# A change to a kernel

A Trainium2 kernel in raw Bass. Each change is traced through the code before it is run; then its result is given, and at the end why.

## The inputs

From the reference program:

~~~python
D_MODEL = 1024
BATCH = 1
SEQ = 1024
DEPTH = 2
N_MIXERS = 2
N_LRU_LAYERS = (DEPTH + N_MIXERS - 1) // N_MIXERS
N_RWKV_LAYERS = DEPTH // N_MIXERS
D_RNN = 1280
LRU_BLOCKS = 10
LRU_BLOCK = D_RNN // LRU_BLOCKS
CONV_WIDTH = 4
LRU_C = 8.0
LRU_MIN_RAD = 0.9
LRU_MAX_RAD = 0.999
RW_HEAD = 64
RW_HEADS = D_MODEL // RW_HEAD
LORA_DECAY = 64
LORA_AAA = 64
LORA_MV = 32
LORA_GATE = 160
N_SHIFT_MIX = 6
RW_GN_EPS = 64e-5
D_FF = ((8 * D_MODEL // 3 + 255) // 256) * 256
D_PLE = 256
RMS_EPS = 1e-6
_first_inputs = first_inputs
_narrow_inputs = first_inputs
DEPTH_2 = 1
CONV_WIDTH_2 = D_MODEL
CONV_SIZE = 31
SSM_WIDTH = D_MODEL // 2
SSM_GROUP = 16
SSM_GROUPS = SSM_WIDTH // SSM_GROUP
SSM_STATE = 64
DT_MIN = 0.001
DT_MAX = 0.1
LN_EPS = 1e-5
IN_SPLITS = (2 * CONV_WIDTH_2, CONV_WIDTH_2, SSM_WIDTH, SSM_WIDTH, D_MODEL, D_MODEL)
IN_WIDTH = sum(IN_SPLITS)
IN_OFFSETS = [int(v) for v in np.cumsum(IN_SPLITS)[:-1]]
_drawn_inputs = setup_inputs
def setup_inputs(seed=0):
    out = dict(first_inputs(seed))
    for name, value in second_inputs(seed + 1).items():
        if name != "x":
            out[name + "_2"] = value
    return out
def setup_inputs(seed=0):
    import zlib
    import numpy as np
    out = dict(_drawn_inputs(seed))
    spreads = {}
    factors = {'conv_b_2': 5.302,
     'conv_ln_gain_2': 3.648,
     'conv_ln_bias_2': 8.0,
     'ssm_lambda_re_2': 64.0,
     'ssm_lambda_im_2': 40.872,
     'ssm_log_dt_2': 44.208,
     'ssm_b_re_2': 57.296,
     'ssm_b_im_2': 58.672,
     'ssm_c_re_2': 58.928,
     'ssm_c_im_2': 56.64,
     'b_ssm_glu_2': 61.1,
     'post_norm_gain_2': 3.592}
    for name, (base, spread) in spreads.items():
        noise = np.random.default_rng([zlib.crc32(name.encode()), seed]).standard_normal(out[name].shape)
        drawn = base * np.exp(spread * noise) if base else spread * noise
        out[name] = jnp.asarray(drawn.astype(out[name].dtype))
    for name, factor in factors.items():
        out[name] = (out[name] * factor).astype(out[name].dtype)
    return out
~~~

## The kernel

This version passes the check below. Parts that the changes do not touch are left out, as marked.

~~~python
import numpy as np
import concourse.bass as bass
from concourse import mybir
from contextlib import ExitStack
P = 128
T = 1024
HALF = 512
D = 1024
DT = D // P
RNN = 1280
RT = RNN // P
FF = 2816
# ... lines 13 to 21 left out
CHUNK = 64
HEAD = 64
# ... lines 24 to 48 left out
    def at(self, n):
        return self.base + n
# ... lines 51 to 59 left out
def build(nc, A, out, stop=None, start=None):
# ... lines 61 to 64 left out
    with ctx:
# ... lines 66 to 93 left out
            def at(self, name, shape, dt, kib):
                return nc.alloc_sbuf_tensor_at(name, shape, dt, offset=self.base + int(kib * 1024))
# ... lines 96 to 119 left out
        pc = sb("rw_pc", [P, DT, T // CHUNK])
# ... lines 121 to 126 left out
        def after(name, n):
            s = sig(name)
            return s.sem, s.at(n)
        def tick(name, by=1):
            return sig(name).sem, by
# ... lines 132 to 145 left out
        class Flow:
# ... lines 147 to 193 left out
            def hi(self, act, upto):
                while self.next_hi <= min(upto, len(self.strips) - 1):
# ... lines 196 to 201 left out
                    act.activation(self.slot(whi, n), self.raw[n], ACT.Copy).then_inc(*tick("w_hi"))
# ... lines 203 to 213 left out
            def half(self, turn, h):
                return ps[self.bank_of[turn]][:, h, :]
# ... lines 216 to 219 left out
            def out(self, turn):
                return tick(f"ps_out_{self.bank_of[turn]}")
# ... lines 222 to 407 left out
        class FastOperand:
# ... lines 409 to 427 left out
            def high(self, act, i, j):
                act.wait_ge(*{0: after("n_raw", j + 1), 1: after("n_raw", 2 * j + 5), 4: after("n_raw", 2 * j + 6),
                              2: after("n_t", j + 1), 3: after("n_t", 2 * j + 6)}[i])
                act.activation(self.hx[i][:, j, :], self.lr[i][:, j, :], ACT.Copy).then_inc(*tick("n_hi"))
            def high_whole(self, act, i):
                act.wait_ge(*after("n_t", 16 if i == 6 else 20))
                act.activation(self.hx[i][:, :, :], self.lr[i][:, :, :], ACT.Copy).then_inc(*tick("n_hi"))
# ... lines 435 to 500 left out
        class LateOperand(FastOperand):
# ... lines 502 to 507 left out
            def high(self, act, i, j):
                act.wait_ge(*{0: after("n_raw", j + 1), 1: after("n_raw", j + 5), 2: after("n_t", j + 1)}[i])
                act.activation(self.hx[i][:, j, :], self.lr[i][:, j, :], ACT.Copy).then_inc(*tick("n_hi"))
            def high_whole(self, act, i):
                act.wait_ge(*(after("n_raw", 12) if i == 4 else after("n_t", {5: 8, 3: 12, 6: 16}[i])))
                act.activation(self.hx[i][:, :, :], self.lr[i][:, :, :], ACT.Copy).then_inc(*tick("n_hi"))
# ... lines 514 to 548 left out
        class FastFeed:
# ... lines 550 to 585 left out
            def emit(self, block, tail, ahead=3):
                W, X, Z, fast, lr = self.W, self.X, self.Z, self.fast, self.lr
# ... lines 588 to 590 left out
                e, s, hx, lx, units = fast.e, fast.s, fast.hx, fast.lx, fast.units
# ... lines 592 to 652 left out
                def _(act):
# ... lines 654 to 665 left out
                    def high(v, i):
                        act.wait_ge(*after(f"x7_in_{i}", 16 * v))
                        act.activation(part(hx, v, i), part(lr, v, i), ACT.Copy).then_inc(*tick("x7_hi"))
# ... lines 669 to 725 left out
                    act.activation(ph, p, ACT.Copy).then_inc(*tick("p_hi"))
                    W.hi(act, at_proj[1])
                    Z.scalar_norm(act)
# ... lines 729 to 743 left out
                def _(dve):
                    def wide(h):
                        return X.rms[:, h * HALF:(h + 1) * HALF].unsqueeze(1).to_broadcast([P, 2, HALF])
# ... lines 747 to 804 left out
                    def low(v, i):
                        dve.wait_ge(*after("x7_hi", 7 * (v - 1) + i + 1))
                        dve.tensor_tensor(part(lx, v, i), part(lr, v, i), part(hx, v, i).bitcast(fp32), ALU.subtract)\
                           .then_inc(*tick("x7_lo"))
                    X.late(dve, fast)
                    for q in range(count):
# ... lines 811 to 826 left out
                        if not more:
                            dve.wait_ge(*after("w_mm", units[q][2] + 1))
                            Z.low(dve, 0)
                            Z.low(dve, 1)
                            Z.sum(dve, 1)
# ... lines 832 to 844 left out
                        if not more:
                            Z.low(dve, 2)
                            Z.low(dve, 3)
# ... lines 848 to 855 left out
                    for m in range(4, DT):
                        Z.low(dve, m)
                    for m in range(2, DT):
                        Z.sum(dve, m)
                    Z.vector_norm(dve)
                    for m in range(DT):
# ... lines 862 to 866 left out
                        Z.scaled(dve, t, at_gate[m]).then_inc(*W.out(W.turn_of[at_gate[m]]))
# ... lines 868 to 919 left out
        PAIRS = T // (2 * CHUNK)
        QD = dram("rw_arbkv", [PAIRS, P, DT, 5, 2 * CHUNK])
        def by_pair(m, j):
            return QD[:, :, m, j, :].rearrange("c p t -> p c t")
        def in_pairs(x):
            return x.rearrange("p (c t) -> p c t", t=2 * CHUNK)
# ... lines 926 to 933 left out
        class SsmPrepare:
            def __init__(self, W, over_h, at, va, cq, spare):
# ... lines 936 to 947 left out
                self.v = {n: over_h(f"sp_{n}", [P, SQ], fp32, 6 + 16 * f * k) for k, n in enumerate(
# ... lines 949 to 996 left out
            def states_out_of(self, act, c):
# ... lines 998 to 1001 left out
                act.activation(self.two[:, :, :].rearrange("p z n -> p (z n)"), W.flat(turn), ACT.Copy).then_inc(*W.out(turn))
# ... lines 1003 to 1020 left out
            def on_vector(self, dve):
# ... lines 1022 to 1072 left out
                def inputs():
                    def wideh(t):
                        return t.unsqueeze(2).to_broadcast([P, SQ, SSM_H])
# ... lines 1076 to 1098 left out
                def states_in(c):
# ... lines 1100 to 1104 left out
                    pr, pi = (pv[:, z, at, :].unsqueeze(3).to_broadcast(dims) for z in range(2))
                    br, bi = (bb[:, z, at, :].unsqueeze(2).to_broadcast(dims) for z in range(2))
                    cmul(self.va[:, 0, :, :, :], self.va[:, 1, :, :, :], pr, pi, br, bi, t, t)
                    dve.engine_nop().then_inc(*tick("sp_va"))
                def states_out(c):
# ... lines 1110 to 1115 left out
                    pr, pi = (pw[:, z, at, :].unsqueeze(3).to_broadcast(dims) for z in range(2))
                    cr, ci = (bc[:, 2 + z, at, :].unsqueeze(2).to_broadcast(dims) for z in range(2))
# ... lines 1118 to 1123 left out
                def feed(c):
# ... lines 1125 to 1127 left out
                    mul(self.dg[:, :, :], const[0:SSM_H, 0, 0:SSM_H].unsqueeze(1).to_broadcast(dims),
                        self.dd[:, 8 * c:8 * c + 8].unsqueeze(2).to_broadcast(dims))
# ... lines 1130 to 1138 left out
                def turn_table():
                    ch(dve.memset(rot[:, 0, :, 0:1], 1.0))
                    ch(dve.memset(rot[:, 1, :, 0:1], 0.0))
                    for i in range(7):
                        m = 1 << i
                        r = self.tmp[:, 0:SQ * m].rearrange("p (q c) -> p q c", q=SQ)
                        wr, wi = (rp[:, 3 + i, z, :].unsqueeze(2).to_broadcast([P, SQ, m]) for z in range(2))
# ... lines 1146 to 1175 left out
        GATE_AT = (0, 1, 2, 3) + tuple(4 + j for j in GATE_OVER)
        KEPT = [f"op_out_{n}_{z}" for n in ("rr", "ks", "aa", "ab", "vv") for z in range(2)]
        KEPT += ["scan_in_a", "scan_in_b", "sc_const"]
        for name in KEPT:
            sig(name)
# ... lines 1181 to 1187 stand in the diff
                self.level = at("sc_level", [P, 5, CHUNK], fp32, 184.75)
                self.first = at("sc_first", [P, CHUNK], fp32, 96.5)
                self.eye = at("sc_eye", [P, CHUNK], fp32, 97)
# ... lines 1191 to 1201 stand in the diff
            MU = {"r": 0, "w": 1, "k": 2, "v": 3, "a": 4, "g": 5}
            def __init__(self, W, xh, xl, tail, pre, stage, early, late, prepare, last_rv, scan):
                self.W, self.xh, self.xl, self.tail, self.pre, self.stage, self.prepare = W, xh, xl, tail, pre, stage, prepare
                self.last_rv, self.scan = last_rv, scan
                tail.next = self
# ... lines 1207 to 1257 left out
            def part(self, pe, n, turn, tiles, xs, signal):
                self.W.enter(pe, turn)
                for i, (j, (h_, l_)) in enumerate(zip(tiles, xs)):
# ... lines 1261 to 1265 left out
            def side(self, pe, m):
# ... lines 1267 to 1272 left out
                for wp, xp in ((whi, xh), (whi, xl), (wlo, xh)):
                    for h in range(2):
                        for j, t in enumerate(turns):
                            rows = slice(j * HEAD, (j + 1) * HEAD)
# ... lines 1277 to 1281 left out
            def gate_part(self, pe, n, turn, i, signal):
# ... lines 1283 to 1286 left out
                for k, (w, x) in enumerate(products):
# ... lines 1288 to 1292 left out
            def scaled(self, dve, j, moved):
# ... lines 1294 to 1296 left out
                groups = (("w", slice(0, HEAD)), ("a", slice(HEAD, P))) if j == 0 else (("g", slice(0, P)),)
                for i, (name, cols) in enumerate(groups):
                    width = cols.stop - cols.start
                    s = self.mu(name) if moved else self.mu1[:, self.MU[name] * DT:(self.MU[name] + 1) * DT]
                    op = dve.tensor_tensor(w[:, :, cols], w[:, :, cols], s.unsqueeze(2).to_broadcast([P, DT, width]), ALU.mult)
# ... lines 1302 to 1323 left out
            def emit(self, block, last_read):
# ... lines 1325 to 1332 left out
                def by_chunk(x):
                    return x.rearrange("p (c t) -> p c t", t=CHUNK)
# ... lines 1335 to 1356 left out
                def _(sp):
# ... lines 1358 to 1375 left out
                    def store(m):
# ... lines 1377 to 1379 left out
                        for i, (name, j) in enumerate((("ks", 0), ("aa", 2), ("rr", 1), ("ab", 3))):
                            sp.wait_ge(*after("op_q", 4 * m + i + 1))
                            if m == DT - 2:
                                sp.dma_start(scan.ops[:, m, j, :], L[name](z)[:, 0:2 * CHUNK])\
                                  .then_inc(*tick("op_out_rr_0" if name == "rr" else "scan_in_b", 16))
# ... lines 1385 to 1389 left out
                    def store_first_pair(m):
                        for i, (name, j) in enumerate((("ks", 0), ("aa", 2), ("rr", 1), ("ab", 3))):
                            sp.wait_ge(*after("op_q", 4 * m + i + 1))
                            src = r_tile(m) if name == "rr" else L[name](m % 2)
                            sp.dma_start(scan.ops[:, m, j, :], src[:, 0:2 * CHUNK]).then_inc(*tick("scan_in_b", 16))
                    def scan_first():
# ... lines 1396 to 1403 left out
                        for k, name in ((0, "scan_in_a"), (4, "scan_in_b")):
# ... lines 1405 to 1407 left out
                        sp.dma_start(scan.ops[:, DT - 2:DT, 4, :], QD[0, :, DT - 2:DT, 4, :]).then_inc(*tick("scan_in_b", 16))
# ... lines 1409 to 1485 left out
                def _(act):
                    def x_high(z, k, src):
                        act.wait_ge(*x_free(z, k))
                        act.activation(xh[:, k, :], src, ACT.Copy).then_inc(*tick("tm_hi"))
# ... lines 1490 to 1508 left out
                    def hidden(j):
                        p = pre[j % 2]
                        act.wait_ge(*after("lora_pre", j + 1))
                        if j == 0:
                            act.activation(p[0:HEAD, :], p[0:HEAD, :], ACT.Tanh).then_inc(*tick("lora_act"))
# ... lines 1514 to 1516 left out
                        act.activation(hid[j][0], p, ACT.Copy).then_inc(*tick("lora_hi"))
                    def put(key, turn, dst):
# ... lines 1519 to 1522 left out
                        act.activation(stage[j % 3], W.flat(turn), ACT.Copy).then_inc(*W.out(turn))
                        act.wait_ge(*W.freed(turn))
                        act.dma_start(dst, in_pairs(stage[j % 3])).then_inc(*tick(f"tm_out_{j % 3}", 16))
                    def put_gate(j):
# ... lines 1527 to 1530 left out
                        act.activation(gates_kept[j], W.flat(turn), ACT.Copy).then_inc(*W.out(turn))
                    def key_out(m):
# ... lines 1533 to 1540 left out
                        act.activation(L["ks"](z), W.flat(turn), ACT.Copy).then_inc(*W.out(turn))
# ... lines 1542 to 1558 left out
                    def powers(m):
# ... lines 1560 to 1567 left out
                        act.activation(pex[:, z, :, 1:1 + CHUNK], by_chunk(L["ss"](z)), ACT.Exp, scale=-DECAY).then_inc(*tick("op_p"))
                        act.wait_ge(*after("op_p", m + 1))
                        act.activation(L["ss"](z), L["ss"](z), ACT.Exp, scale=DECAY).then_inc(*tick("op_pi"))
                        for e in range(2):
                            act.activation(pc[(1 - e) * HEAD:(2 - e) * HEAD, m, :], pex[e * HEAD:(e + 1) * HEAD, z, :, CHUNK], ACT.Copy)\
# ... lines 1573 to 1641 left out
                def _(dve):
# ... lines 1643 to 1714 left out
                    def finish_rest(m):
# ... lines 1716 to 1722 left out
                        dve.tensor_tensor(by_chunk(rr), by_chunk(rr), pex[:, z, :, 1:1 + CHUNK], ALU.mult).then_inc(*tick("op_q"))
# ... lines 1724 to 1757 left out
                    dve.memset(reset[:, 0:T:CHUNK], 0.0).then_inc(*tick("op_consts"))
# ... lines 1759 to 1793 left out
        def first_layer():
            PART = (5, 5)
            with ExitStack() as c:
# ... lines 1797 to 1815 left out
                fh = [at(f"fast0_xh{i}", [P, 4, HALF], r32, k) for i, k in enumerate(places)]
                fl = [at(f"fast0_xl{i}", [P, 4, HALF], r32, k + 8) for i, k in enumerate(places)]
                fr = [at(f"fast0_xr{i}", [P, 4, HALF], fp32, k + 8) for i, k in enumerate(places)]
# ... lines 1819 to 1836 left out
                pex = at("op_p", [P, 2, T // CHUNK, 1 + CHUNK], fp32, 136)
                ks, sw, ss, aa = (at(f"op_{n}", [P, 2, T], fp32, 144.25 + 8 * k) for k, n in enumerate(("k", "w", "s", "a")))
# ... lines 1839 to 1843 left out
                X = Operand(W, 0, "norm_mix0", xh, xl, rms[:, 0, :], rms[:, 1, :])
                Y = FastOperand(W, "norm_ffn0", fh, fl, fr, ftmp[:, :], rms[:, 0, :], rms[:, 1, :])
                Z = Operand(W, 1, "norm_ple0", zh, zl, rms[:, 0, :], up[:, :], gate[:, :], rms[:, 1, :])
# ... lines 1847 to 1860 left out
                F = FastFeed(W, 0, fast, Y, Z, fr, (p[:, :, :], ph[:, :, :], pl_[:, :, :], gate[:, :], up[:, :], fg))
# ... lines 1862 to 1876 left out
                with nc.Block() as block:
                    @block.sync
                    def _(sp):
# ... lines 1880 to 1888 left out
                        for n in range(RT):
                            if n >= 2:
                                sp.wait_ge(*after("lru_mm", n - 1))
                            for j, name in enumerate(("gate_a", "gate_x")):
# ... lines 1893 to 1900 left out
                    def _(pe):
                        def lru_gates(n):
                            pe.wait_ge(*after(f"gw_in_{n % 2}", 32 * (n // 2 + 1)))
                            pe.wait_ge(*after("conv", 4 * n + 4))
                            for j, t in enumerate(gate_turns[n]):
# ... lines 1906 to 1941 left out
                    def _(act):
# ... lines 1943 to 1955 left out
                        def y_high(n):
# ... lines 1957 to 1959 left out
                            act.activation(ys[n][0], raw_y[n], ACT.Copy).then_inc(*tick("y_hi"))
# ... lines 1961 to 1993 left out
                        for m, s in enumerate(at_out[0]):
# ... lines 1995 to 1997 left out
                        for m, s in enumerate(at_out[1]):
# ... lines 1999 to 2014 left out
                    def _(pl):
# ... lines 2016 to 2028 left out
                        for m, s in enumerate(at_out[0]):
# ... lines 2030 to 2032 left out
                        for m, s in enumerate(at_out[1]):
# ... lines 2034 to 2040 left out
                    def _(dve):
# ... lines 2042 to 2046 left out
                        for n, v in enumerate((RMS_EPS, GN_EPS, LN_EPS, 0.0, RMS_EPS * RMS_EPS)):
# ... lines 2048 to 2084 left out
                        def conv(n):
                            if n > 0:
                                dve.wait_ge(*after("conv", 4 * n))
                            dve.tensor_copy(rec[:, 0:3], col(9, n).to_broadcast([P, 3])).then_inc(*tick("rec_lead"))
# ... lines 2089 to 2141 left out
                        for m, s in enumerate(at_out[0]):
                            add(0, m, s)
                        for m, s in enumerate(at_out[1]):
# ... lines 2145 to 2168 left out
                W.passed()
                operands_passed(2)
        @stage
        def rwkv_scan(QD, pc, o, room):
            NC = T // CHUNK
# ... lines 2174 to 2180 stand in the diff
                                                           room.S, room.grown)
            bank = [ps[b // 2][:, b % 2, :] for b in range(8)]
            eight = [b.rearrange("p (m t) -> p m t", m=DT) for b in bank]
            four = [b.rearrange("p (m t) -> p m t", m=4) for b in bank]
            paired = [b.rearrange("p (e g t) -> p e g t", e=2, g=4) for b in bank]
# ... lines 2186 to 2189 left out
            def half(e):
                return slice(e * HEAD, (e + 1) * HEAD)
            def by_m(t):
                return t.unsqueeze(1).to_broadcast([P, DT, CHUNK])
            def part(t, l, b):
                return t.rearrange("p m (g b c) -> p (m g) b c", b=2, c=2 << l)[:, :, b, :]
            def part_of_tile(t, l, b):
                return t.rearrange("p (g b c) -> p g b c", b=2, c=2 << l)[:, :, b, :]
            def part_of_two(t, l):
                return t.rearrange("p e (g b c) -> p e g b c", b=2, c=2 << l)[:, :, :, 0, :]
# ... lines 2200 to 2208 left out
            for n in PERIODS:
                for j in range(5):
                    if step(n, j) is not None:
                        order[step(n, j)] = len(order)
                        if STEPS[j][1] < LEVELS - 1:
# ... lines 2214 to 2232 left out
            for n in PERIODS:
                if chunk(n - 3) and n - 3 < NC - 1:
                    claim(("S", n - 3))
                if chunk(n + 1):
                    claim_score(n + 1)
                if chunk(n - 2):
                    claim(("Z", n - 2))
                if turned_in(n, 2):
                    claim_time(*turned_in(n, 2))
                if chunk(n - 2):
                    claim(("U", n - 2), 2)
# ... lines 2244 to 2246 left out
            def place(key):
                return 4 + turn[key] % RING
# ... lines 2249 to 2254 left out
            def out(key):
                return tick(f"ring_{turn[key] % RING}")
# ... lines 2257 to 2259 left out
            with nc.Block() as block:
                @block.sync
                def _(sp):
# ... lines 2263 to 2265 left out
                    def load_a(n):
                        sp.wait_ge(*after("sc_raw", 2 * n + 2))
                        sp.wait_ge(*after("sc_first", 2 * n + 2))
                        for e in range(2):
                            sp.dma_start(G[half(1 - e), n % 4, e, :, 0:CHUNK], QD[n // 2, half(e), :, AT, (n % 2) * CHUNK:(n % 2 + 1) * CHUNK])\
# ... lines 2271 to 2290 left out
                def _(pe):
                    def score(n):
                        x = ops[:, :, :, (n % 2) * CHUNK:(n % 2 + 1) * CHUNK]
                        for h in range(2):
                            if n < 2:
                                pe.wait_ge(*(after("scan_in_a", 16) if h == 0 else after("scan_in_b", 144)))
# ... lines 2297 to 2303 left out
                            for m in range(4 * h, 4 * h + 4):
                                for z, src in enumerate((BT, KT)):
                                    for e in range(2):
                                        r = half(1 - e if z == 0 else e)
                                        mm = pe.matmul(four[place(("score", n, h, e))][r, m - 4 * h, :].rearrange("p (j t) -> p j t", j=2),
# ... lines 2309 to 2311 left out
                    def in_time(p, name):
# ... lines 2313 to 2317 left out
                        for m in range(DT):
                            for e in range(2):
                                mm = pe.transpose(eight[place(("time", p, name, e))][:, m, :],
                                                  ops[half(e), m, TURNED[name], :], seye[half(e), :])
                        mm.then_inc(*tick("pe_time"))
                    def grow(w):
# ... lines 2324 to 2329 left out
                        pe.wait_ge(*after("sc_NT", iw + 1))
                        for m in range(DT):
                            mw = pe.matmul(part_of_two(paired[iw % 2][half(m % 2), :, m // 2, :], lw), NT[:, iw % NTS, m, :],
                                           part_of_two(XT[:, cw % TURNS, :, m, :], lw), start=True, stop=True)
                        mw.then_inc(*tick("pe_W"))
                    def spread(x):
                        cx, lx = x
                        ix = order[x]
                        pe.wait_ge(*after("sc_W", 4 * ix + 4))
# ... lines 2339 to 2347 stand in the diff
                            grow(w)
                        if x is not None:
                            spread(x)
                    def zed(n):
                        pe.wait_ge(*gone(("score", n, 1, 1)))
# ... lines 2353 to 2355 left out
                        enter(pe, ("Z", n))
                        for m in range(DT):
                            for e in range(2):
                                mm = pe.matmul(eight[place(("Z", n))][half(e), m, :], G[:, n % 4, e, m, 0:CHUNK], UV[:, n % 4, e, m, :],
                                               start=True, stop=True)
                        mm.then_inc(*tick("pe_Z"))
                    def u_step(n):
                        pe.wait_ge(*after("sc_XX", order[n, LEVELS - 1] + 1))
                        pe.wait_ge(*gone(("Z", n)))
# ... lines 2365 to 2371 stand in the diff
                        pe.wait_ge(*gone(("U", n)))
                        pe.wait_ge(*gone(("time", n // 2, "B", 1)))
                        enter(pe, ("S", n))
                        for m in range(DT):
                            for e in range(2):
                                mm = pe.matmul(eight[place(("S", n))][half(1 - e), m, :], BK[:, n % 4, e, m, :], UV[:, n % 4, e, m, :],
                                               start=True, stop=True)
                        mm.then_inc(*tick("pe_S"))
                    def out_of_state(n):
# ... lines 2381 to 2384 left out
                        for m in range(DT):
                            for e in range(2):
                                mm = pe.matmul(eight[place(("y", n))][half(e), m, :], UV[half(1 - e), n % 4, e, m, :],
                                               rt[half(1 - e), m, a * CHUNK:(a + 1) * CHUNK],
                                               start=(m == 0), stop=False, skip_group_check=True)
                        mm.then_inc(*tick("pe_ys"))
                    def out_of_scores(n):
                        pe.wait_ge(*gone(("U", n)))
                        for m in range(DT):
                            for e in range(2):
                                mm = pe.matmul(eight[place(("y", n))][half(e), m, :], UV[:, n % 4, e, m, :],
                                               G[:, n % 4, e, m, CHUNK:2 * CHUNK], start=False, stop=(m == DT - 1), skip_group_check=True)
# ... lines 2397 to 2422 left out
                def _(act):
                    def w_out(w):
                        if w is None:
                            return
                        c, l = w
                        i = order[w]
                        act.wait_ge(*after("pe_W", i + 1))
                        if c == 0:
# ... lines 2431 to 2437 stand in the diff
                        if n == 2:
                            act.wait_ge(*after("op_out_aa_0", 0))
                        if n >= 4:
                            act.wait_ge(*after("sc_NT", order[n - 4, LEVELS - 1] + 1))
                        for e in range(2):
                            act.activation(Gx[n % 4][half(1 - e), :, :], G[half(1 - e), n % 4, e, :, 0:CHUNK], ACT.Copy).then_inc(*tick("sc_raw"))
                    def time_out(p, name, e, a):
                        dst = UV if name == "V" else BK
                        act.wait_ge(*after("pe_time", 3 * p + 1 + ("K", "B", "V").index(name)))
                        if p >= 2:
                            act.wait_ge(*(after("pe_y", 2 * p - 2) if name == "V" else after("pe_S", 2 * p - 3 + a)))
                        act.activation(dst[half(1 - e if name == "B" else e), (2 * p + a) % 4, e, :, :],
                                       eight[place(("time", p, name, e))][half(a), :, :], ACT.Copy).then_inc(*out(("time", p, name, e)))
                    def z_out(n):
# ... lines 2452 to 2458 stand in the diff
                           .then_inc(*out(("U", n)))
                    def y_out(n):
                        act.wait_ge(*after("pe_y", n + 1))
                        act.activation(o[:, :, n * CHUNK:(n + 1) * CHUNK], eight[place(("y", n))], ACT.Copy).then_inc(*out(("y", n)))
                    to_gx(0)
# ... lines 2464 to 2491 left out
                        if chunk(n - 2):
                            u_out(n - 2)
                        if not even and turned_in(n, 4):
                            for e in range(2):
                                time_out(*turned_in(n, 4), e, 0)
                @block.gpsimd
# ... lines 2498 to 2504 stand in the diff
                        if n >= 4:
                            pl.wait_ge(*after("pe_U", n - 3))
                        if n == 0:
                            pl.wait_ge(*after("sc_zero", 2))
                        else:
                            pl.wait_ge(*after("sc_NT", max(i for (c, l), i in order.items() if c + LAG[l] < n) + 1))
                        for e in range(2):
                            if e == 1:
                                pl.wait_ge(*after("sc_first", 2 * n + 1))
                            pl.tensor_tensor(XX[half(e), n % 4, :, :], G[half(1 - e), n % 4, e, :, 0:CHUNK], by_m(sfirst[:, :])[half(1 - e), :, :],
                                             ALU.mult).then_inc(*tick("sc_first"))
                        pl.wait_ge(*after("sc_first", 2 * n + 2))
                        pl.tensor_tensor(x, x, by_m(seye[:, :]), ALU.add).then_inc(*tick("sc_eye_added"))
                    def level(w):
# ... lines 2519 to 2522 left out
                        pl.wait_ge(*after("sc_raw", 2 * n + 2))
                        if i >= NTS:
                            pl.wait_ge(*after("pe_W", i - NTS + 1))
                        pl.tensor_tensor(NT[:, i % NTS, :, :], Gx[n % 4], by_m(slevel[:, l, :]), ALU.mult)\
# ... lines 2527 to 2533 stand in the diff
                    pl.wait_ge(*after("sc_const", 64))
                    begin(0)
                    for n in PERIODS:
                        for j in range(5):
                            level(step(n, j))
                            if n == 0 and j == 0:
                                for l in range(2, LEVELS):
                                    zero(l)
                            if j == 1 and chunk(n - 3) and n - 3 < NC - 1:
                                keep(n - 3)
                        if chunk(n + 1):
                            begin(n + 1)
                @block.vector
                def _(dve):
                    def score_out(n):
# ... lines 2549 to 2551 left out
                        for h in range(2):
# ... lines 2553 to 2555 left out
                            for e in range(2):
                                dve.tensor_tensor(G[:, n % 4, e, 4 * h:4 * h + 4, :], four[place(("score", n, h, e))],
                                                  smask[:, :, :].rearrange("p a t -> p (a t)").unsqueeze(1).to_broadcast([P, 4, P]),
                                                  ALU.mult).then_inc(*out(("score", n, h, e)))
                    def turn_over(n, name):
                        for e in range(2):
                            dve.transpose(XT[half(1 - e), n % TURNS, e, :, :].rearrange("p m t -> p (m t)"),
                                          XX[half(e), n % 4, :, :].rearrange("p m t -> p (m t)")).then_inc(*tick(name))
                    def turned(n):
                        dve.wait_ge(*after("sc_eye_added", n + 1))
                        if n >= TURNS:
                            dve.wait_ge(*after("pe_W", order[n - TURNS, LEVELS - 1] + 1))
                        turn_over(n, "sc_turned")
                    def x_out(x):
# ... lines 2570 to 2576 left out
                        mine = part(XX[:, n % 4, :, :], l, 1)
                        dve.tensor_tensor(mine, part(eight[2 + k % 2], l, 1), mine, ALU.add).then_inc(*tick("sc_XX"))
                        if l < LEVELS - 1:
                            dve.wait_ge(*after("sc_XX", k + 1))
                            turn_over(n, "sc_XT")
                    def u_out(n):
                        dve.wait_ge(*after("pe_U", n + 1))
                        dve.tensor_copy(UV[half(0), n % 4, 1, :, :], eight[place(("U", n))][half(0), :, :]).then_inc(*out(("U", n)))
                    def state_out(n):
# ... lines 2586 to 2599 stand in the diff
                    dve.wait_ge(*after("sc_clear", 1))
                    dve.wait_ge(*after("sc_const", 64))
                    score_out(0)
                    turned(0)
                    for n in PERIODS:
                        x_out(before(n, 0))
                        if chunk(n - 3) and n - 3 < NC - 1:
                            state_out(n - 3)
                        x_out(before(n, 1))
                        if chunk(n + 1):
                            score_out(n + 1)
                        x_out(before(n, 2))
                        x_out(before(n, 3))
                        if chunk(n + 1):
# ... lines 2614 to 2617 left out
            passed({"sc_const": 64, "scan_in_a": 16, "scan_in_b": 144})
            passed({f"at_in_{k}": 32 * ((NC - k + 3) // 4) for k in range(4)})
            passed({"rt_in": 32 * PAIRS, "sc_SU": 2 * NC, "pe_score": 2 * NC, "pe_time": 3 * PAIRS, "sc_raw": 2 * NC, "sc_first": 2 * NC, "sc_turned": 2 * NC,
                    "sc_XT": 2 * len(turned_order), "sc_zero": LEVELS})
            passed({n: 16 * (PAIRS - 1) for n in ("ops_in_ar", "ops_in_bk", "ops_in_v")})
            passed({f"ring_{b}": sum(incs[b::RING]) for b in range(RING)})
            passed({n: len(order) for n in ("pe_W", "pe_XX", "sc_NT", "sc_XX")})
            passed({"sc_W": 4 * len(order), "sc_clear": 1})
            passed({n: NC for n in ("sc_eye_added", "pe_Z", "pe_U", "pe_ys", "pe_y", "sc_S")})
            passed({"pe_S": NC - 1})
        class TimeMixOut:
# ... lines 2629 to 2636 left out
            def emit(self, block, Y, fast):
# ... lines 2638 to 2696 left out
                def _(act):
# ... lines 2698 to 2702 left out
                    def roots(q):
                        for k in (2 * q, 2 * q + 1):
# ... lines 2705 to 2707 left out
                            act.activation(self.rs[k % 4], W.flat(self.vars[k]), ACT.Ln, scale=1.0 / HEAD, bias=eps[:, 1:2])\
# ... lines 2709 to 2712 left out
                    def high(k):
                        act.wait_ge(*after("ro_gated", k + 1))
                        act.activation(self.hi[:, k, :], o[:, k, :], ACT.Copy).then_inc(*tick("ro_hi"))
# ... lines 2716 to 2736 left out
                    for m, n in enumerate(at):
# ... lines 2738 to 2749 left out
                def _(pl):
                    for m, n in enumerate(at):
# ... lines 2752 to 2758 left out
                def _(dve):
                    def centre(k):
                        dve.wait_ge(*after("ro_sum", k + 1))
                        dve.scalar_tensor_tensor(out=o[:, k, :], in0=W.flat(self.sums[k]), scalar=-1.0 / HEAD, in1=o[:, k, :],
# ... lines 2763 to 2786 left out
                    for m, n in enumerate(at):
# ... lines 2788 to 2857 left out
        class HybridIn:
            LEAD = TAPS - 1
            AT_ONCE = 7
            def __init__(self, W, xh, xl, tail, room):
# ... lines 2862 to 2873 left out
                for j, (kind, i) in enumerate(self.order):
# ... lines 2875 to 2881 left out
            def emit(self, block, last_read):
# ... lines 2883 to 2889 left out
                func = {"zc": ACT.Silu, "u": ACT.Copy, "zs": ACT.Silu, "gc": ACT.Sigmoid, "gs": ACT.Sigmoid}
# ... lines 2891 to 2943 left out
                def _(act):
# ... lines 2945 to 2952 left out
                    for m in range(DT):
                        act.wait_ge(*after("x12", m + 1))
                        act.activation(xh[:, m, :], tmp[m % 2], ACT.Copy).then_inc(*tick("x12_hi"))
# ... lines 2956 to 3089 left out
        def second_layer():
            with ExitStack() as c:
# ... lines 3092 to 3124 left out
                X = LateOperand(W, "norm_ffn1", fh, fl, fr, None, rms[:, 0, :], rms[:, 1, :])
                Z = Operand(W, 0, "norm_ple1", zh, zl, rms[:, 0, :], up[:, :], gate[:, :], rms[:, 1, :])
# ... lines 3127 to 3148 left out
        def hybrid():
            with ExitStack() as c:
# ... lines 3151 to 3174 left out
                with nc.Block() as block:
# ... lines 3176 to 3254 left out
                    def _(act):
# ... lines 3256 to 3263 left out
                        def y_high(m):
                            act.wait_ge(*after("glu_z", m + 1))
                            act.wait_ge(*after("w_mm", at_glu[-1] + 1))
                            act.activation(yh[:, m, :], y[:, m, :], ACT.Copy).then_inc(*tick("y_hi"))
                        def c_high(k):
                            act.wait_ge(*after("ln_y", k + 1))
                            act.activation(ch[:, k, :], H[:, k, :], ACT.Copy).then_inc(*tick("c_hi"))
# ... lines 3271 to 3287 left out
                        for m in range(DT):
                            W.hi(act, at_so[m] + 2)
                            act.wait_ge(*after("co_added", m + 1))
                            act.activation(mh[:, m, :], H[:, m, :], ACT.Copy).then_inc(*tick("m_hi"))
# ... lines 3292 to 3390 left out
        class SsmTail:
# ... lines 3392 to 3400 left out
            def high(self, act, m, y):
                act.wait_ge(*after("sy_t", m + 1))
                act.activation(self.yh[:, m, :], y[:, m, :], ACT.Copy).then_inc(*tick("y_hi"))
# ... lines 3404 to 3409 left out
        def ssm(block, at, early, y, tail):
# ... lines 3411 to 3437 left out
            def _(pe):
# ... lines 3439 to 3463 left out
                def place(k, g):
                    return ps[3 - k % 2][:, g % 2, (g // 2) * P:(g // 2 + 1) * P]
# ... lines 3466 to 3519 left out
            def _(act):
                def turned(k):
                    act.wait_ge(*after("pe_ut", k + 1))
                    act.activation(ut[:, 8 * k:8 * k + 8, :].rearrange("p g c -> p (g c)"), flat[1], ACT.Copy).then_inc(*tick("su_t"))
                def states(k):
# ... lines 3525 to 3527 left out
                    act.activation(b[:, k % 2, :, :, :].rearrange("p z q c -> p (z q c)"), flat[2], ACT.Copy).then_inc(*tick("sb_b"))
                def chunks(k):
# ... lines 3530 to 3532 left out
                    act.activation(uc[:, k % 2, :, :, :].rearrange("p g j h -> p j g h"),
                                   flat[0].rearrange("p (j g h) -> p j g h", j=SC, g=8), ACT.Copy).then_inc(*tick("su_c"))
# ... lines 3535 to 3690 left out
~~~

## The check

Each version is built for the chip and then run in the instruction-level simulator with its race detector on. The run must end, and the outputs must be finite and agree with the reference within bounds. A version can fail by a data race, a semaphore race, a deadlock, NaN or inf, wrong values, a read of memory that it has not written, or a refusal by the build. The simulator fills memory that was never written with NaN and refuses most reads of bytes that still belong to an earlier tile.

## Change 1, to the kernel above

~~~diff
--- before.py
+++ after.py
@@ -1181,7 +1181,7 @@
         class ScanRoom:
             def __init__(self, at):
                 self.G = at("sc_G", [P, 4, 2, DT, P], fp32, 32)
-                self.Z = at("sc_Z", [P, 2, DT, HEAD], fp32, 64)
+                self.Z = at("sc_Z", [P, DT, HEAD], fp32, 64)
                 self.ops = at("sc_ops", [P, DT, 5, 2 * CHUNK], fp32, 72)
                 self.rt = at("sc_rt", [P, DT, 2 * CHUNK], fp32, 92)
                 self.mask = at("sc_mask", [P, 2, CHUNK], fp32, 96)
@@ -1191,11 +1191,11 @@
                 self.UV = at("sc_UV", [P, 4, 2, DT, HEAD], fp32, 97.25)
                 self.XX = at("sc_XX", [P, 4, DT, CHUNK], fp32, 113.25)
                 self.XT = at("sc_XT", [P, 3, 2, DT, CHUNK], fp32, 121.25)
-                self.NT = at("sc_NT", [P, 5, DT, CHUNK], fp32, 133.25)
-                self.Wt = [at(f"sc_Wt{l}", [P, DT, CHUNK], fp32, k) for l, k in enumerate((144.25, 146.25, 150.25, 68, 70))]
-                self.grown = at("sc_grown", [P, DT, HEAD], fp32, 148.25)
+                self.NT = at("sc_NT", [P, 4, DT, CHUNK], fp32, 133.25)
+                self.Wt = [at(f"sc_Wt{l}", [P, DT, 2, CHUNK], fp32, k) for l, k in enumerate((144.25, 148.25, 172.25, 176.25, 68))]
+                self.grown = at("sc_grown", [P, DT, HEAD], fp32, 141.25)
                 self.BK = at("sc_BK", [P, 4, 2, DT, HEAD], fp32, 152.25)
-                self.S = at("sc_S", [P, 2, DT, HEAD], fp32, 176.25)
+                self.S = at("sc_S", [P, DT, HEAD], fp32, 66)
                 early, late = at("sc_Gx", [P, 2, DT, CHUNK], fp32, 180.25), at("sc_Gy", [P, 2, DT, CHUNK], fp32, 168.25)
                 self.Gx = [early[:, 0, :, :], early[:, 1, :, :], late[:, 0, :, :], late[:, 1, :, :]]
         class TimeMixIn:
@@ -2174,7 +2174,7 @@
             PAIRS = NC // 2
             LEVELS = 5
             RING = 4
-            NTS = 5
+            NTS = 4
             TURNS = 3
             smask, slevel, sfirst, seye, ops, rt = room.mask, room.level, room.first, room.eye, room.ops, room.rt
             G, BK, UV, XX, XT, Gx, NT, Wt, Z, S, grown = (room.G, room.BK, room.UV, room.XX, room.XT, room.Gx, room.NT, room.Wt, room.Z,
@@ -2339,9 +2339,8 @@
                         if ix >= 2:
                             pe.wait_ge(*after("sc_XX", ix - 1))
                         for m in range(DT):
-                            for e in range(2):
-                                mx = pe.matmul(part_of_tile(eight[2 + ix % 2][half(e), m, :], lx, 1), Wt[lx][half(e), m, :],
-                                               part_of_tile(XX[half(e), cx % 4, m, :], lx, 1), start=True, stop=True)
+                            mx = pe.matmul(part_of_tile(eight[2 + ix % 2][:, m, :], lx, 1), Wt[lx][:, m, :, :],
+                                           part_of_tile(XX[:, cx % 4, m, :], lx, 1), start=True, stop=True)
                         mx.then_inc(*tick("pe_XX"))
                     def inverse(w, x):
                         if w is not None:
@@ -2365,7 +2364,7 @@
                         enter(pe, ("U", n))
                         for m in range(DT):
                             for e in range(2):
-                                mm = pe.matmul(eight[place(("U", n))][half(1 - e), m, :], XX[half(e), n % 4, m, :], Z[half(e), n % 2, m, :],
+                                mm = pe.matmul(eight[place(("U", n))][half(1 - e), m, :], XX[half(e), n % 4, m, :], Z[half(e), m, :],
                                                start=True, stop=True)
                         mm.then_inc(*tick("pe_U"))
                     def state(n):
@@ -2431,7 +2430,7 @@
                             act.wait_ge(*after("sc_zero", l + 1))
                         for q in range(2):
                             for e in range(2):
-                                act.activation(part_of_two(Wt[l][half(e), q:DT:2, :], l), part_of_two(paired[i % 2][half(q), e, :, :], l),
+                                act.activation(part_of_two(Wt[l][half(e), q:DT:2, e, :], l), part_of_two(paired[i % 2][half(q), e, :, :], l),
                                                ACT.Copy).then_inc(*tick("sc_W"))
                     def to_gx(n):
                         act.wait_ge(*gone(("score", n, 1, 1)))
@@ -2452,7 +2451,9 @@
                         act.wait_ge(*after("pe_Z", n + 1))
                         if n == 0:
                             act.wait_ge(*after("op_out_ab_0", 0))
-                        act.activation(Z[:, n % 2, :, :], eight[place(("Z", n))], ACT.Copy).then_inc(*out(("Z", n)))
+                        if n >= 1:
+                            act.wait_ge(*after("pe_U", n))
+                        act.activation(Z[:, :, :], eight[place(("Z", n))], ACT.Copy).then_inc(*out(("Z", n)))
                     def u_out(n):
                         act.wait_ge(*after("pe_U", n + 1))
                         act.activation(UV[half(1), n % 4, 0, :, :], eight[place(("U", n))][half(1), :, :], ACT.Copy)\
@@ -2498,7 +2499,7 @@
                 def _(pl):
                     def zero(l):
                         pl.wait_ge(*after(("op_out_ks_0", "op_out_ks_0", "op_out_ks_1", "op_out_ab_1", "op_out_ab_1")[l], 0))
-                        pl.memset(Wt[l][:, :, :], 0.0).then_inc(*tick("sc_zero"))
+                        pl.memset(Wt[l][:, :, :, :], 0.0).then_inc(*tick("sc_zero"))
                     def begin(n):
                         x = XX[:, n % 4, :, :]
                         pl.wait_ge(*gone(("score", n, 1, 1)))
@@ -2527,7 +2528,7 @@
                           .then_inc(*tick("sc_NT"))
                     def keep(n):
                         pl.wait_ge(*gone(("S", n)))
-                        pl.tensor_tensor(S[:, 1 - n % 2, :, :], grown[:, :, :], pc[:, :, n:n + 1].to_broadcast([P, DT, HEAD]), ALU.mult)\
+                        pl.tensor_tensor(S[:, :, :], grown[:, :, :], pc[:, :, n:n + 1].to_broadcast([P, DT, HEAD]), ALU.mult)\
                           .then_inc(*tick("sc_S"))
                     zero(0)
                     zero(1)
@@ -2586,14 +2587,14 @@
                         a = n % 2
                         dve.wait_ge(*after("pe_S", n + 1))
                         dve.wait_ge(*after("sc_S", n + 1))
-                        dve.tensor_tensor(grown[:, :, :], eight[place(("S", n))], S[:, a, :, :], ALU.add).then_inc(*out(("S", n)))
+                        dve.tensor_tensor(grown[:, :, :], eight[place(("S", n))], S[:, :, :], ALU.add).then_inc(*out(("S", n)))
                         dve.wait_ge(*gone(("S", n)))
                         if n >= 3:
                             dve.wait_ge(*after("pe_y", n - 2))
                         for e in range(2):
                             dve.tensor_tensor(UV[half(1 - e), (n + 1) % 4, e, :, :], grown[half(1 - e), :, :],
                                               pc[half(1 - e), :, n:n + 1].to_broadcast([HEAD, DT, HEAD]), ALU.mult).then_inc(*tick("sc_SU"))
-                    dve.memset(S[:, 0, :, :], 0.0).then_inc(*tick("sc_S"))
+                    dve.memset(S[:, :, :], 0.0).then_inc(*tick("sc_S"))
                     for e in range(2):
                         dve.memset(UV[half(1 - e), 0, e, :, :], 0.0).then_inc(*tick("sc_SU"))
                     dve.memset(XT[:, :, :, :, :], 0.0).then_inc(*tick("sc_clear"))
~~~

### Trace

1. The hunks, in order.
- ScanRoom: Z goes from two slots to one (2 KiB at 64).
- ScanRoom: NT goes from 5 to 4 slots. Each Wt grows to `[P, DT, 2, CHUNK]` (4 KiB) at 144.25, 148.25, 172.25, 176.25, 68. grown moves to 141.25. S goes to one slot at 66.
- `NTS = 4`.
- spread: one 128-row matmul per m instead of two half-row ones, into bank 2 + ix%2.
- u_step: Z loses its slot index.
- w_out: writes block e of Wt in half e.
- z_out: one Z slot, plus a wait on `pe_U` n for n >= 1.
- zero: 4-D memset.
- keep, state_out and the memset of S: one S slot.

2. Do the new tiles overlap inside the scan? In KiB:
- G 32-64, Z 64-66, S 66-68, Wt4 68-72, ops 72-92, rt 92-96.
- UV 97.25-113.25, XX to 121.25, XT to 133.25.
- NT is 4·8·64·4 = 8192 bytes, to 141.25; grown to 143.25.
- Wt0 144.25-148.25, Wt1 148.25-152.25, BK 152.25-168.25, Gy 168.25-172.25.
- Wt2 172.25-176.25, Wt3 176.25-180.25, Gx 180.25-184.25, level from 184.75.

These are disjoint, and no space grows past the old end.

3. Is the spread product still right? The stationary operand is Wt[:, m] with 128 rows and 2·64 = 128 columns. Block e holds values only in half e, because w_out writes `Wt[l][half(e), q:DT:2, e, :]`. The other blocks must be zero, and `pl.memset(Wt[l][:, :, :, :], 0.0)` clears them all. ACT waits `after("sc_zero", l + 1)` when c == 0, before its first write. Output partition e·64+c therefore sums only half e. The eight outputs occupy the columns that the old code used, within one bank and with disjoint columns per m. Both halves of XX are written in begin. The operands are legal: SBUF in, fp32 PSUM out, 128 rows and 128 columns. `sc_W` still counts 4 per step, matching `4 * ix + 4`.

4. Does one Z slot hold? z_out(1) overwrites Z after `pe_U` reaches 1, which is u_step(0) complete. u_step(n) waits `gone(("Z", n))`. At n = 15 the wait is for 15, and u_step(14) supplies it. The increment is on the last matmul, and the Trainium skill states that matmuls complete in program order. This closes.

5. Does one S slot hold? The memset gives `sc_S` = 1. state_out(0) waits for 1, reads S and writes grown, then signals S gone. keep(0) waits for that and overwrites S, so `sc_S` = 2. state_out(1) waits for 2 before it reads S and rewrites grown. The last keep, n = 14, follows the same chain. This closes by `pl.wait_ge(*gone(("S", n)))`.

6. Can four NT slots deadlock? level of step i waits `pe_W` for i-3, which is grow of step i-4 complete. With five steps in a period, step j = 4 needs grow at j = 0 of the same period, whose NT was produced four levels earlier on Pool. keep(n-3) stands after level at j = 1 and needs S(n-3), an early claim in the period. No cycle appears in the printed lines, though the middle of the PE loop is left out.

7. What did the previous stage hold in the moved ranges? `ks, sw, ss, aa = (at(f"op_{n}", [P, 2, T], fp32, 144.25 + 8 * k)`. Each z takes 1024·4 = 4 KiB. So ks z0 is 144.25-148.25, ks z1 148.25-152.25, aa z0 168.25-172.25 and aa z1 172.25-176.25. Their stores to DRAM signal `op_out_{n}_{z}`. KEPT lists those names, and the scan waits on them with count 0 above the base, so the stores may still be in flight when the scan begins.

8. Do the waits in zero match the new places? The unchanged tuple is `("op_out_ks_0", "op_out_ks_0", "op_out_ks_1", "op_out_ab_1", "op_out_ab_1")`.
- Before: Wt0 144.25-146.25 and Wt1 146.25-148.25 both lay in ks z0, and Wt2 at 150.25 in ks z1. The tuple fits the old map.
- After: Wt0 lies in ks z0, which fits. Wt1 covers 148.25-152.25, all of ks z1, yet zero(1) waits only for `op_out_ks_0`. The last ks z1 store belongs to m = 7, after the m = 6 store that ks_0 covers. Pool runs zero(0) and zero(1) before its `sc_const` wait, so nothing printed there orders the memset after the ks_1 read.

Completion of one DMA says nothing of another: the Trainium skill's DMA page states that DMAs on one queue are not ordered in completion, and only the semaphore's full count is proof. The access is a Pool write against a DMA read of the same SBUF bytes.

9. The same test for Wt2: 172.25-176.25 is aa z1, while zero(2) waits for `op_out_ks_1`. Neither names `op_out_aa_1`, and begin(0) rests on the scan inputs, not on that store. to_gx(2) waits `op_out_aa_0` for Gy at 168.25, so that reuse of these buffers carries its own wait.

10. S at 66-68: the declaration of ab is left out. Z at 64 waits `op_out_ab_0`, and the old Wt3 and Wt4 at 68 and 70 waited `op_out_ab_1`. That implies ab z0 at 64-68 and z1 at 68-72. The new `dve.memset(S[:, :, :], 0.0)` opens the DVE block with no wait, where the old S stood at 176.25. If the inference holds, this write also races with the ab_0 store. Z itself keeps its ab_0 wait, and Wt4 keeps ab_1.

11. Could an unseen line order these? A wait for every store at the end of the earlier block would make the count-0 waits needless, and the KEPT list argues against that. The end of that block is left out, so this is the remaining doubt.

12. Arithmetic, slots and counts inside the scan hold. The fault is in the hand-over from the previous stage: buffers moved while their waits stayed. The DVE memset of S over ab z0 and the Pool memset of Wt1 over ks z1 come first, and Wt2 over aa z1 follows. The first two stand at the very start of the block on every schedule. The forecast is a data race between a memset and an outstanding store's read.

Verdict before the run: it fails with a data race (chance of passing: 7 in 100).

### Result

The version failed with a data race.

~~~text
RaceCondition: Single-core race (core 0)
WRITE(sc_Wt1_333) without proper synchronization with prior op READ(op_k_290) that updates signal11 to 97, but this WRITE only waited on signal11 >= 65. The prior op is SDMA packets on HWDGE queue of SP (qSPDynamicHW) engines 0,1,2,3,4,5,6,7,8,9,10,11,12,13,14,15 (#286 on engine 0).
Prior Instruction I-9176 :  SP DMACopy wait:S[signal125]>=30 out=[dt.float32@sc_ops_322_set+4480:[[5120, 128], [1, 128]]] in=[dt.float32@op_k_290_set+1024:[[2048, 128], [1, 128]]] queue=qSPDynamicHW mode=Copy oob_is_err=True cce_op=AluOpType.bypass single_packet=False ant_dge_precooked=False  update:S[signal11]+=16
Current Instruction I-17919 :  PL Memset wait:S[signal2]>=65 out=[dt.float32@sc_Wt1_333_set:[[1024, 128], [1, 1024]]] mode=Const constant=0  update:S[signal47]++1
~~~

## Trying a fix

Step 8 names the tile and buffer but another store. The prior read starts at 1024 of `op_k`, ks z1, and writes `sc_ops` at 4480 = 7·640: m = 7, j = 0, 128 columns. `store_first_pair` issues such a copy and signals `scan_in_b`, so signal11 is likely that; its 97 belongs to the read. The memset's own wait is signal2 >= 65, likely `op_out_ks_0`. Moving Wt1 to 148.25 put it over all of ks z1. It needs `op_out_ks_1` and the full `scan_in_b` count, 144. By steps 9 and 10, Wt2 needs `op_out_aa_1` and the S memset, likely, `op_out_ab_0`. Later zeros follow `begin(0)`, whose score wait already covers `scan_in_b`. Waits keep the new map; moving tiles again would not.

~~~diff
--- before.py
+++ after.py
@@ -2499,5 +2499,7 @@
                 def _(pl):
                     def zero(l):
-                        pl.wait_ge(*after(("op_out_ks_0", "op_out_ks_0", "op_out_ks_1", "op_out_ab_1", "op_out_ab_1")[l], 0))
+                        pl.wait_ge(*after(("op_out_ks_0", "op_out_ks_1", "op_out_aa_1", "op_out_ab_1", "op_out_ab_1")[l], 0))
+                        if l == 1:
+                            pl.wait_ge(*after("scan_in_b", 144))
                         pl.memset(Wt[l][:, :, :, :], 0.0).then_inc(*tick("sc_zero"))
                     def begin(n):
@@ -2595,4 +2597,5 @@
                             dve.tensor_tensor(UV[half(1 - e), (n + 1) % 4, e, :, :], grown[half(1 - e), :, :],
                                               pc[half(1 - e), :, n:n + 1].to_broadcast([HEAD, DT, HEAD]), ALU.mult).then_inc(*tick("sc_SU"))
+                    dve.wait_ge(*after("op_out_ab_0", 0))
                     dve.memset(S[:, :, :], 0.0).then_inc(*tick("sc_S"))
                     for e in range(2):
~~~

Each memset now follows the stores that read its bytes: Wt1 the whole-tile store and the first-pair copy, Wt2 the aa z1 store, S the ab z0 store. No address or increment changes. The awaited `scan_in_b` and `op_out_ab_0` DMAs are issued in the earlier block, and `begin(0)` needs `scan_in_b` anyway, so no new cycle is expected. The place of ab is inferred, and a left-out reader of 66-68 or a fault later in the scan could still show. Chance of passing: 79 in 100.

The patched version passed the check.

The pass confirms the missing order for `sc_Wt1`; the patched version was not run on a chip. The patch cures that fault and gives up the overlap of the Wt1 memset with the copies. Two waits were added before that memset, and one pass does not show that both are needed. No run tested the Wt2 and S hunks alone, and ab z0's place is a guess from waits. The branch `if m == DT - 2` in `store` also copies `ab` into `scan.ops` and signals `scan_in_b`, for which the S memset does not wait, but it reads only the first 128 columns: 64-64.5 if ab z0 is 64-68, outside S. The wait before the S memset also holds back those of UV and XT. Wt3, now at 176.25, still names `op_out_ab_1`, its wait for 68.

## Why change 1 failed

The rule is the DMA page's in the Trainium skill: a DMA is proved complete only by its full semaphore count, and nothing is ordered across the DMA engines. Within one ring a later packet's write does come after an earlier packet's read, so a later DMA's full count can cover an earlier DMA's reads where it runs behind them in every ring they use. Here the memset was ordered only after signal11 at 65, short of the read's 97. Before the change `sc_Wt2` at 150.25 reused only the upper half of ks z1. The first-pair copy reads 148.25-148.75, outside it, and the wait for `op_out_ks_1` covered the store. On a chip, zeros could enter `sc_ops` if the memset overtook the copy.

The trace in hindsight. The forecast was right. Step 8 decided it, with the right tile and bytes, but it named the store behind `op_out_ks_1`, and the reported read ticks another semaphore. Whether a wait for `op_out_ks_1` alone would cover that read depends on whether the copy stands before the last ks z1 store in the rings, and those lines are left out. Step 8's "Completion of one DMA says nothing of another" is too broad for a read: within one ring a later packet's write comes after an earlier packet's read.

Step 7's "Their stores to DRAM signal `op_out_{n}_{z}`" is true of those stores but is not the full list of readers: `store_first_pair` also copies from these tiles into SBUF.

The message reports one race, so step 9's Wt2 over aa z1 and step 10's S over ab z0 rest on code reading alone. The patched version waits for `op_out_aa_1` and `op_out_ab_0` there, and its pass does not show that either wait was needed. Step 11's doubt is settled for the reported read: nothing ordered it.

To carry over. When a tile moves onto a buffer that an earlier stage still copies out, list every DMA that reads the new bytes, SBUF-to-SBUF copies included, and check that the first write is ordered after each of those reads: by the full count of that DMA, or by that of a later DMA whose writes stand behind the read in every ring it uses.
